# A change to a kernel

A Trainium2 kernel in Tile. Each change is traced through the code before it is run; then its result is given, and at the end why.

## The inputs

From the reference program:

~~~python
D_MODEL = 1024
BATCH = 1
SEQ = 2048
DEPTH = 1
CTX_LEN = 256
GRID_W = 64
MIX_WIDTH = 2 * D_MODEL
CONV_WIDTH = MIX_WIDTH // 2
SSM_WIDTH = MIX_WIDTH - CONV_WIDTH
CONV_TAPS = 31
CONV_PAD = CONV_TAPS // 2
SSM_GROUP = 16
SSM_GROUPS = SSM_WIDTH // SSM_GROUP
SSM_STATE = 64
DT_MIN = 1e-3
DT_MAX = 1e-1
EPS = 1e-6
IN_COLS = 3 * CONV_WIDTH + 2 * SSM_WIDTH
SPLITS = (CONV_WIDTH, 2 * CONV_WIDTH, 3 * CONV_WIDTH, 3 * CONV_WIDTH + SSM_WIDTH)
U_START = 3 * CONV_WIDTH
kernel_name = 'hybrid_conformer_s5_prefix_dit_layer'
_first_inputs = setup_inputs
_narrow_inputs = setup_inputs
~~~

The reference program's inputs, by name, type and shape:

~~~text
x: float32 [1, 2048, 1024]
c: float32 [1, 1024]
ctx: float32 [1, 256, 1024]
c_ctx: float32 [1024]
norm_g: float32 [1, 1024]
w_ada: float32 [1, 1024, 3072]
b_ada: float32 [1, 3072]
w_in: float32 [1, 1024, 5120]
conv_dw: float32 [1, 31, 1024]
conv_db: float32 [1, 1024]
conv_ln_g: float32 [1, 1024]
conv_ln_b: float32 [1, 1024]
ssm_a_re: float32 [1, 2, 64, 64]
ssm_a_im: float32 [1, 2, 64, 64]
ssm_log_dt: float32 [1, 2, 64]
ssm_b_re: float32 [1, 2, 64, 64, 16]
ssm_b_im: float32 [1, 2, 64, 64, 16]
ssm_c_re: float32 [1, 2, 64, 16, 64]
ssm_c_im: float32 [1, 2, 64, 16, 64]
ssm_d: float32 [1, 1024]
ssm_glu_w: float32 [1, 1024, 1024]
ssm_glu_b: float32 [1, 1024]
w_out: float32 [1, 2048, 1024]
final_g: float32 [1024]
~~~

## The kernel

This version passes the check below. Parts that the changes do not touch are left out, as marked.

~~~python
import math
from contextlib import ExitStack
import concourse.bass as bass
import concourse.tile as tile
from concourse import mybir
F32 = mybir.dt.float32
F32R = mybir.dt.float32r
I32 = mybir.dt.int32
AF = mybir.ActivationFunctionType
ALU = mybir.AluOpType
MUL, ADD, SUB = ALU.mult, ALU.add, ALU.subtract
P = 128
D = 1024
SEQ = 2048
CTX = 256
T = 8
NC_ = SEQ // T
NX = CTX // T
NCOL = NC_ + NX
KT = D // P
NB = SEQ // 512
GR = 64
GH = 16
TAPS = 31
PAD = TAPS // 2
GRIDW = 64
ROWS = SEQ // GRIDW
EPS = 1e-6
LN_QUARTER = ((), (0, 5, 8, 10), (0, 4, 7, 9), (0, 4, 7, 9))
H_LAST = (0, 2, 1, 3)
EARLY = 5
U_BEHIND = (1, 2, 4, 5, 6)
RATE = 4.8
GATES_AHEAD = 2
X_AT = (0, 3, 7, 9)
SQ_H = (0, 1)
MAGIC = 12582912.0
TWO_PI = 2.0 * math.pi
S_C, S_NG, S_BA, S_DW, S_DB, S_LG, S_LB, S_GB, S_D = 0, 16, 24, 48, 296, 304, 312, 320, 328
S_W = 344
C_ID, C_INV, C_POS, C_MASK, C_HPI, C_32, C_MAG = 0, 128, 256, 544, 560, 561, 562
C_W = 564
def _rsqrt(nc, pool, v, n, tag):
    it = pool.tile([P, n], I32, tag=f"{tag}i", name=f"{tag}i")
    y = pool.tile([P, n], I32, tag=f"{tag}y", name=f"{tag}y")
    p = pool.tile([P, n], F32, tag=f"{tag}p", name=f"{tag}p")
    nc.vector.tensor_scalar(it, v.bitcast(I32), 1, None, op0=ALU.logical_shift_right)
    nc.vector.tensor_scalar(y, it, -1.0, 1597463007.0, op0=MUL, op1=ADD)
    yf = y.bitcast(F32)
    for _ in range(3):
        nc.vector.scalar_tensor_tensor(p, yf, -0.5, yf, op0=MUL, op1=MUL)
        nc.vector.tensor_tensor(p, p, v, op=MUL)
        nc.vector.scalar_tensor_tensor(yf, p, 1.5, yf, op0=ADD, op1=MUL)
    return yf
class K:
    pass
def build(ctx: ExitStack, tc: tile.TileContext, ins: dict, out: bass.AP):
    nc = tc.nc
    DR = bass.MemoryType.DRAM
    PS = bass.MemoryType.PSUM
    const = ctx.enter_context(tc.tile_pool(name="const", bufs=1))
    dram = ctx.enter_context(tc.tile_pool(name="dram", bufs=1, space=DR))
    wp = ctx.enter_context(tc.tile_pool(name="wp", bufs=2))
    stage = ctx.enter_context(tc.tile_pool(name="stage", bufs=3))
    mm = ctx.enter_context(tc.tile_pool(name="mm", bufs=3, space=PS))
    parstack = ExitStack()
    par = parstack.enter_context(tc.tile_pool(name="par", bufs=1))
    tp = parstack.enter_context(tc.tile_pool(name="toe", bufs=1))
    u_d = [dram.tile([P, SEQ], F32, name=f"u_d{i}") for i in range(KT)]
    uc_d = [dram.tile([P, CTX], F32, name=f"uc_d{i}") for i in range(KT)]
    y_d = [dram.tile([P, SEQ], F32, name=f"y_d{i}") for i in range(KT)]
    sg_d = [dram.tile([P, SEQ], F32, name=f"sg_d{i}") for i in range(KT)]
    cg_d = [dram.tile([P, SEQ], F32, name=f"cg_d{i}") for i in range(KT)]
    cv_d = [dram.tile([P, SEQ], F32, name=f"cv_d{i}") for i in range(KT)]
    toe_d = [dram.tile([P, 240], F32, name=f"toe_d{i}") for i in range(GR // 4)]
    f_d = [dram.tile([P, 2, 4, P], F32, name=f"f_d{i}") for i in range(GR // 4)]
    gate_d = dram.tile([2, D], F32, name="gate_d")
    mix_d = [dram.tile([4, P, 16, P], F32, name=f"mix_d{i}") for i in range(NB)]
    cst = const.tile([P, C_W], F32, name="cst")
    nc.sync.dma_start(cst, ins["consts"])
    sml = const.tile([P, S_W], F32, name="sml")
# ... lines 82 to 87 left out
    lre = par.tile([P, GR, T], F32, name="lre")
    lim = par.tile([P, GR, T], F32, name="lim")
    mag8, frq, frh, frl, kbr, kbi = (par.tile([P, GR], F32, name=n)
                                     for n in ("mag8", "frq", "frh", "frl", "kbr", "kbi"))
    ada = const.tile([P, 16, 2], F32, name="ada")
    ga = const.tile([P, KT, 2], F32, name="ga")
# ... lines 94 to 98 left out
    def mm3(ps, wh, wl, rh, rl, first, end, link=False):
        i = nc.tensor.matmul(ps, wh, rh, start=first, stop=False)
        if (first or link) and last[0] is not None:
            tc.add_manual_dep(i.ins, last[0].ins.name, mybir.DependencyInfo(
                mybir.DependencyClass.NoSync, mybir.DependencyReason.DATA), reason="order")
        nc.tensor.matmul(ps, wh, rl, start=False, stop=False)
        last[0] = nc.tensor.matmul(ps, wl, rh, start=False, stop=end)
    hh, xraw = {}, {}
    vstack, tstack, xstack, hstack, pstack = (ExitStack() for _ in range(5))
    vp = vstack.enter_context(tc.tile_pool(name="vp", bufs=2))
    xbp = xstack.enter_context(tc.tile_pool(name="xb", bufs=2))
    hpool = {}
    for nb in (0, 1, 3):
        hpool[nb] = hstack.enter_context(tc.tile_pool(name=f"h{nb}", bufs=1, side="right"))
    tstack2 = ExitStack()
    gpp = tstack2.enter_context(tc.tile_pool(name="gpp", bufs=1, space=PS))
    nps = pstack.enter_context(tc.tile_pool(name="nps", bufs=2, space=PS))
    order = [None]
    def inorder(i):
        if order[0] is not None:
            tc.add_manual_dep(i.ins, order[0].ins.name, mybir.DependencyInfo(
                mybir.DependencyClass.NoSync, mybir.DependencyReason.DATA), reason="order")
        order[0] = i
    def load_x(nb):
        for k in range(KT):
            if nb == 2:
                xt = hpool[3].tile([P, 512], F32, tag=f"s{k}", name="xt")
            elif k < 7:
                xt = hpool[nb].tile([P, 512], F32, tag=f"s{8 + k}", name="xt")
            else:
                xt = xbp.tile([P, 512], F32, tag="x", bufs=6, name="xt")
            inorder(nc.sync.dma_start(xt, ins["x_t"][k * P:(k + 1) * P, nb * 512:(nb + 1) * 512]))
            xraw[k, nb] = xt
    def diag(rs, nt):
        dg = stage.tile([P, nt, P], F32, tag="sa", name="dg")
        st(dg, ident.unsqueeze(1).to_broadcast([P, nt, P]), float(D), rs.unsqueeze(2).to_broadcast([P, nt, P]),
           op0=MUL, op1=MUL)
        return dg
    def squares(xts, n, nb=None):
        if nb not in (2, 3):
            ss = nps.tile([P, n], F32, tag="ss", bufs=1, name="ss")
        for k in range(KT):
            if nb in SQ_H:
                sq = hpool[nb].tile([P, n], F32, tag=f"s{k}", name="sq")
            elif nb is not None and k == 0:
                sq = stage.tile([P, n], F32, tag="sa", name="sqa")
            else:
                sq = xbp.tile([P, n], F32, tag="sq", name="sq")
            act(sq, xts[k], AF.Square)
            if nb not in (2, 3):
                q = k % 4
                nc.tensor.matmul(ss[32 * q:32 * q + 32], inv[:, 0:32], sq, start=(k < 4), stop=(k >= 4),
                                 skip_group_check=True)
            elif k == 0:
                sc, one = sq, inv[:, 0:1]
            else:
                pt(sc, sc, sq, op=ADD)
        if nb not in (2, 3):
            sc, one = stage.tile([P, n], F32, tag="sa", name="ssc"), cst[:, C_32:C_32 + 1]
            act(sc, ss, AF.Copy)
        return sc, one
    def rms(tag, sums, n):
        nt = n // P
        sc, one = sums
        tm = nps.tile([P, nt], F32, tag="misc", bufs=1, name="sst")
        for i in range(nt):
            nc.tensor.matmul(tm[:, i:i + 1], sc[:, i * P:(i + 1) * P], one, start=True, stop=True)
        v = const.tile([P, nt], F32, tag="nv" + tag, name="nv")
        vs(v, tm, EPS, None, op0=ADD)
        rs = _rsqrt(nc, const, v, nt, "nr" + tag)
        rb = nps.tile([P, n], F32, tag="rb", name="rb")
        dg = diag(rs, nt)
        for i in range(nt):
            nc.tensor.matmul(rb[:, i * P:(i + 1) * P], inv, dg[:, i], start=True, stop=True)
        return rb
    def modulate(xts, rb, n, which, part_of):
        for k in range(KT):
            hi, lo = part_of(k)
            sh_ = ada[:, k, which:which + 1]
            st(xts[k], xts[k], ga[:, k, which:which + 1], rb, op0=MUL, op1=MUL)
            act(hi, xts[k], AF.Identity, bias=sh_)
            st(lo, xts[k], sh_, hi.bitcast(F32), op0=ADD, op1=SUB)
    def xs_of(nb):
        return [xraw[k, nb] for k in range(KT)]
    def part_of(nb):
        def f(k):
            hh[k, nb] = (hpool[nb].tile([P, 512], F32R, tag=f"s{2 * k}", name="hi"),
                         hpool[nb].tile([P, 512], F32R, tag=f"s{2 * k + 1}", name="lo"))
            return hh[k, nb]
        return f
    def weights(src, pool=wp, tag=""):
        raw = wp.tile([P, KT, P], F32, tag="wraw", bufs=1, name="wraw")
        nc.sync.dma_start(raw, src)
        return split(raw, pool, tag)
    def split(raw, pool=wp, tag=""):
        hi = pool.tile([P, KT, P], F32R, tag=f"whi{tag}", name="whi")
        lo = pool.tile([P, KT, P], F32R, tag=f"wlo{tag}", name="wlo")
        act(hi, raw, AF.Copy)
        pt(lo, raw, hi.bitcast(F32), op=SUB)
        return hi, lo
    def project(w, rhs, nb, ks=range(KT), ps=None):
        if ps is None:
            ps = mm.tile([P, 512], F32, tag="mm", name="ps")
        for k in ks:
            rh, rl = rhs[k, nb]
            mm3(ps, w[0][:, k], w[1][:, k], rh, rl, k == 0, k == KT - 1, k == ks[0])
        return ps
    def chain(m):
        tc.add_manual_dep(m.ins, last[0].ins.name, mybir.DependencyInfo(
            mybir.DependencyClass.NoSync, mybir.DependencyReason.DATA), reason="order")
    def w_in(ct):
        return weights(ins["w_in"][ct])
    late = K()
    def both(first, held, then):
        yield from first
        while held:
            yield glu(*held.pop())
        yield from then
    dlast = [None]
    def dv(i):
        if dlast[0] is not None:
            tc.add_manual_dep(i.ins, dlast[0].ins.name, mybir.DependencyInfo(
                mybir.DependencyClass.NoSync, mybir.DependencyReason.DATA), reason="order")
        dlast[0] = i
    def conv_tile(ct):
        v = vp.tile([P, SEQ], F32, tag="v", name="v")
        if ct < KT // 2:
            vq = v.rearrange("p (e c a) -> p a e c", e=2, a=T // 2)
            half = [v.rearrange("p (e r m) -> p e r m", e=2, m=GRIDW // 2)[:, e] for e in range(2)]
        else:
            vq = v.rearrange("p (c a e) -> p a e c", e=2, a=T // 2)
            half = [v.rearrange("p (m e w) -> p e m w", e=2, w=GRIDW)[:, e] for e in range(2)]
        return v, vq, half
    def glu_gate(vq, ps, nb):
        act(vq[:, nb], ps.rearrange("p (j c) -> p j c", j=2), AF.Sigmoid)
    def glu(vq, ps, nb):
        return vt(vq[:, nb], ps.rearrange("p (j c) -> p j c", j=2), vq[:, nb], op=MUL)
    def taps(ct, v, half):
        row = ct < KT // 2
        kw = sml[:, S_DW + TAPS * ct:S_DW + TAPS * (ct + 1)]
        M = GRIDW // 2 if row else ROWS // 2
        shp = [P, ROWS, M] if row else [P, M, GRIDW]
        q_shp = [P, ROWS, M + 1] if row else [P, M + 1, GRIDW]
        def at(t_, lo, hi):
            return t_[:, :, lo:hi] if row else t_[:, lo:hi, :]
        S_ = late.fir.tile(shp, F32, tag="S", name="fS")
        p_ = late.fps.tile(shp, F32, tag="P", name="fP")
        q_ = late.fir.tile(q_shp, F32, tag="Q", name="fQ")
        r_ = late.fps.tile(shp, F32, tag="R", name="fR")
# ... lines 248 to 251 left out
        nc.gpsimd.memset(at(q_, 0, 1), 0.0)
        yield vt(S_, half[0], half[1], op=ADD)
        late.fr = act(r_, S_, AF.Identity, scale=tap[2](0), bias=db[:, 1, ct:ct + 1])
        todo = [(n, acc, src, o, j) for n, (acc, src, js, o) in enumerate((
            (p_, half[0], range(-7, 8), 0), (q_, half[1], range(-7, 9), 1), (r_, S_, range(-7, 9), 0)))
            for j in sorted(js, key=abs)[1:]]
        rank = {}
        for x in todo:
            rank.setdefault(x[0], []).append(x)
        for i in range(15):
            for n in range(3):
                if i < len(rank[n]):
                    n, acc, src, o, j = rank[n][i]
                    lo_, hi_ = max(-o, -j), min(M, M - j)
                    yield st(at(acc, lo_ + o, hi_ + o), at(src, lo_ + j, hi_ + j), tap[n](j),
                             at(acc, lo_ + o, hi_ + o), op0=MUL, op1=ADD)
        if row:
            y = [v.rearrange("p (a e r b) -> p e r b a", a=T // 2, e=2, r=ROWS)[:, e] for e in range(2)]
            tk = [t_.rearrange("p r (b a) -> p r b a", a=T // 2) for t_ in (p_, r_, S_)]
            qk = [q_[:, :, i:i + M].rearrange("p r (b a) -> p r b a", a=T // 2) for i in range(2)]
        else:
            y = [v.rearrange("p (j m e b) -> p e m b j", j=T, m=M, e=2)[:, e] for e in range(2)]
            tk = [t_.rearrange("p m (b j) -> p m b j", j=T) for t_ in (p_, r_, S_)]
            qk = [q_[:, i:i + M, :].rearrange("p m (b j) -> p m b j", j=T) for i in range(2)]
        yield vt(y[0], tk[0], qk[0], op=ADD)
        yield vt(S_, p_, at(q_, 1, M + 1), op=ADD)
        yield vt(y[1], tk[1], tk[2], op=SUB)
        nc.sync.dma_start(cv_d[ct], v)
    def b_load(q):
        bq = late.fir.tile([P, 2, 16, GH], F32, tag="bq", name="bq")
        for i, nm in enumerate(("b_re", "b_im")):
            nc.sync.dma_start(bq[:, i], ins[nm][:, 16 * q:16 * q + 16, :])
        return bq
    def bbar(q, bq):
        g_ = slice(16 * q, 16 * q + 16)
        shp = [P, 16, GH]
        bb = late.fir.tile([P, 33, GH], F32, tag="bb", name="bb")
        tb = stage.tile(shp, F32, tag="sa", name="tb")
        bbr, bbn = bb[:, 0:16], bb[:, 16:32]
        nc.gpsimd.memset(bb[:, 32], 0.0)
        a, b = (t_[:, g_].unsqueeze(2).to_broadcast(shp) for t_ in (br, bi))
        dv(vt(bbr, bq[:, 0], a, op=MUL))
        dv(vt(tb, bq[:, 1], b, op=MUL))
        dv(vt(bbr, bbr, tb, op=SUB))
        dv(vt(bbn, bq[:, 0], b, op=MUL))
        dv(vt(tb, bq[:, 1], a, op=MUL))
        dv(st(bbn, bbn, -1.0, tb, op0=MUL, op1=SUB))
        return bb
    def toeplitz():
        for b4 in range(GR // 4):
            g0 = 4 * b4
            cc = late.fir.tile([P, 2, 4, GH], F32, tag="cc", bufs=2, name="cc")
            for i, nm in enumerate(("c_re", "c_im")):
                nc.sync.dma_start(cc[:, i], ins[nm][:, g0:g0 + 4, :])
            if b4 % 4 == 0:
                bq = b_load(b4 // 4)
            fs, sums = [], []
            for h in range(2):
                ff = tp.tile([P, 2, 2, T, GH], F32, tag="ff", bufs=2, name="ff")
                shp = [P, 2, T, GH]
                g_ = slice(g0 + 2 * h, g0 + 2 * h + 2)
                cr, ci = (cc[:, i, 2 * h:2 * h + 2].unsqueeze(2).to_broadcast(shp) for i in range(2))
                lr_, li_ = (l[:, g_].unsqueeze(3).to_broadcast(shp) for l in (lre, lim))
                for i, (p, q, op) in enumerate(((lr_, li_, SUB), (li_, lr_, ADD))):
                    pp = late.fir.tile(shp, F32, tag="pp", bufs=4, name="pp")
                    pt(ff[:, i], cr, p, op=MUL)
                    pt(pp, ci, q, op=MUL)
                    sums.append((ff[:, i], pp, op))
                fs.append(ff)
            yield
            if b4 % 4 == 0:
                bb = bbar(b4 // 4, bq)
            yield
            for f_, pp, op in sums:
                dv(vt(f_, f_, pp, op=op))
            for h in range(2):
                nc.sync.dma_start(f_d[b4][:, :, 2 * h:2 * h + 2], fs[h].rearrange("p i g j h -> p i g (j h)"))
            yield
            tz = gpp.tile([P, 512], F32, tag="g", name="tz")[:, 0:2 * P].rearrange("p (d q) -> p d q", d=2)
            first = True
            for d in range(2):
                for i in range(2):
                    for pr, par in ((0, 0), (0, 1), (1, 0), (1, 1)):
                        sl = slice(64 * par, 64 * par + 64)
                        q4, n = 2 * pr + par, 16 * i + 4 * (b4 % 4) + 2 * pr + d
                        m = nc.tensor.matmul(tz[32 * q4:32 * q4 + 32, d],
                                             bb[sl, n:n + 2, :].rearrange("p g h -> p (g h)"),
                                             fs[pr][sl, i, d].rearrange("p j h -> p (j h)"),
                                             start=(i == 0), stop=(i == 1), skip_group_check=True)
                        if first:
                            chain(m)
                        first = False
            last[0] = m
            yield
            tzs = late.fir.tile([P, 240], F32, tag="tzs", name="tzs")
# ... lines 347 to 351 left out
    def scan_in(ct, w, nbs):
        for nb in nbs:
            ps = project(w, hh, nb)
            us = stage.tile([P, 512], F32, tag="sa", name="us")
            act(us.rearrange("p (j c) -> p j c", j=2)[:, ::-1], ps.rearrange("p (j c) -> p j c", j=2), AF.Copy)
            nc.sync.dma_start(u_d[ct][:, (NB - 1 - nb) * 512:(NB - nb) * 512], us)
    def scan_in_ctx(ct, w):
        ps = mm.tile([P, CTX], F32, tag="mm", name="psc")
        for k in range(KT):
            mm3(ps, w[0][:, k], w[1][:, k], late.hch[:, k], late.hcl[:, k], k == 0, k == KT - 1)
        us = late.sp.tile([P, CTX], F32, tag="usc", bufs=4, name="usc")
        act(us.rearrange("p (j c) -> p j c", j=T)[:, ::-1], ps.rearrange("p (j c) -> p j c", j=T), AF.Copy)
        nc.sync.dma_start(uc_d[ct], us)
    gates = [(16 + ct, cg_d[ct]) for ct in range(KT)] + [(32 + ct, sg_d[ct]) for ct in range(KT)]
    def gate_tile(w, dst, nbs):
        for nb in nbs:
            ps = project(w, hh, nb)
            gs = stage.tile([P, 512], F32, tag="sa", name="gs")
            act(gs, ps, AF.Silu)
            nc.sync.dma_start(dst[:, nb * 512:(nb + 1) * 512], gs)
    def gate_tiles():
        for ct, dst in gates[:-2]:
            w = w_in(ct)
            for nb in range(NB):
                yield gate_tile(w, dst, (nb,))
        ws = [w_in(ct) for ct, _ in gates[-2:]]
        for nb in H_LAST:
            for w, (_, dst) in zip(ws, gates[-2:]):
                yield gate_tile(w, dst, (nb,))
    with tc.tile_pool(name="wa", bufs=4, side="right") as wap, \
            tc.tile_pool(name="st", bufs=1, side="right") as sp:
        are = sp.tile([P, GR], F32, name="are")
        aim = sp.tile([P, GR], F32, name="aim")
        ldt = sp.tile([P, GR], F32, name="ldt")
        inorder(nc.sync.dma_start(are, ins["a_re"]))
        inorder(nc.sync.dma_start(aim, ins["a_im"]))
        for d in range(2):
            inorder(nc.sync.dma_start(ldt[64 * d:64 * d + 64], ins["log_dt"][d:d + 1, :].broadcast_to([64, GR])))
        cxs = []
        for i in range(4):
            cr = xbp.tile([P, 2, CTX], F32, tag="x", bufs=6, name="cr")
# ... lines 393 to 395 left out
        for h in (1, 0):
            for k in range(KT):
                for c in range(2):
                    wa = hpool[3 if h else 1].tile([P, 512], F32, tag=f"s{2 * k + c}", name="wa")
# ... lines 400 to 403 left out
        for i, ct in enumerate([*range(24, 32), 8, 0, 24]):
            wa = wap.tile([P, KT, P], F32, tag="wa", name="wuc")
# ... lines 406 to 410 left out
        late.sp = sp
        sil = sp.tile([P, KT, 32], F32, name="sil")
# ... lines 413 to 415 left out
        def sm(dt=F32, tag=None):
            cnt[0] += 1
            return sp.tile([P, GR], dt, tag=tag or f"sm{cnt[0]}", name=f"sm{cnt[0]}")
# ... lines 419 to 440 left out
        vt(xr, are, dt_, op=MUL)
# ... lines 442 to 461 left out
        st(ra, n, -C1, phi, op0=MUL, op1=ADD)
        st(ra, n, -C2, ra, op0=MUL, op1=ADD)
        st(r, n, -C3, ra, op0=MUL, op1=ADD)
        vs(r, r, -3.1415925, 3.1415925, op0=ALU.max, op1=ALU.min)
        sn, cs, sh = sm(), sm(), sm()
        act(sn, r, AF.Sin)
        act(sh, r, AF.Sin, scale=0.5)
        act(cs, r, AF.Abs)
        act(cs, cs, AF.Sin, scale=-1.0, bias=hpi)
        lr1, lr, li = sm(), sm(), sm()
        vt(lr1, em1, cs, op=MUL)
        vt(sh, sh, sh, op=MUL)
        st(lr1, sh, -2.0, lr1, op0=MUL, op1=ADD)
        vs(lr, lr1, 1.0, None, op0=ADD)
        vt(li, mag, sn, op=MUL)
        f8, rh = sm(), sm()
        IH = 1.2734375
        IL = T / TWO_PI - IH
        vs(rh, ra, MAGIC / 512.0, MAGIC / 512.0, op0=ADD, op1=SUB)
        vt(ra, ra, rh, op=SUB)
        vs(f8, rh, IH, None, op0=MUL)
        vs(t0, f8, MAGIC, MAGIC, op0=ADD, op1=SUB)
        vt(f8, f8, t0, op=SUB)
        vs(t0, rh, IL, None, op0=MUL)
        st(t0, ra, IH + IL, t0, op0=MUL, op1=ADD)
        st(t0, n, -C3 * T / TWO_PI, t0, op0=MUL, op1=ADD)
        vt(f8, f8, t0, op=ADD)
        vs(t0, f8, MAGIC, MAGIC, op0=ADD, op1=SUB)
        vt(f8, f8, t0, op=SUB)
        nc.vector.tensor_copy(frq, f8)
        vs(frh, f8, 768.0, 768.0, op0=ADD, op1=SUB)
        vt(frl, f8, frh, op=SUB)
        c8, s8 = sm(), sm()
        act(s8, f8, AF.Sin, scale=6.283185)
        act(c8, f8, AF.Abs)
        act(c8, c8, AF.Sin, scale=-6.283185, bias=hpi)
        den = sm()
        br = tp.tile([P, GR], F32, name="br")
        bi = tp.tile([P, GR], F32, name="bi")
        vt(den, are, are, op=MUL)
        vt(t0, aim, aim, op=MUL)
        vt(den, den, t0, op=ADD)
        nc.vector.reciprocal(den, den)
        vt(br, lr1, are, op=MUL)
        vt(t0, li, aim, op=MUL)
        vt(br, br, t0, op=ADD)
        vt(br, br, den, op=MUL)
        vt(bi, li, are, op=MUL)
        vt(t0, lr1, aim, op=MUL)
        vt(bi, bi, t0, op=SUB)
        vt(bi, bi, den, op=MUL)
        kr, ki = sm(), sm()
        vt(kr, lr, c8, op=MUL)
        vt(t0, li, s8, op=MUL)
        vt(kr, kr, t0, op=ADD)
        vt(ki, li, c8, op=MUL)
        vt(t0, lr, s8, op=MUL)
        vt(ki, ki, t0, op=SUB)
        vt(kbr, kr, br, op=MUL)
        vt(t0, ki, bi, op=MUL)
        vt(kbr, kbr, t0, op=SUB)
        vt(kbi, kr, bi, op=MUL)
        vt(t0, ki, br, op=MUL)
        vt(kbi, kbi, t0, op=ADD)
        rbc = rms("c", squares(cxs, CTX), CTX)
        ba = sml[:, S_BA:S_BA + 16].rearrange("p (i c) -> p i c", c=4)
        for h in (1, 0):
            adps = (nps if h else mm).tile([P, 512], F32, tag="misc" if h else "mm", bufs=1 if h else 3, name="adps")
            for k in range(KT):
                for c in range(2):
                    nc.tensor.matmul(adps[32 * c:32 * c + 32], sil[:, k], was[h, k, c],
                                     start=(k == 0), stop=(k == KT - 1), skip_group_check=True)
            adc = stage.tile([64, 512], F32, tag="sa", name="adc")
            act(adc, adps[0:64], AF.Copy)
            adt = nps.tile([P, 4, 64], F32, tag="misc", bufs=1, name="adt")
            for c in range(4):
# ... lines 538 to 546 left out
        late.hch = vp.tile([P, KT, CTX], F32R, tag="v", name="hch")
        late.hcl = vp.tile([P, KT, CTX], F32R, tag="v", name="hcl")
        modulate(cxs, rbc, CTX, 1, lambda k: (late.hch[:, k], late.hcl[:, k]))
        rbs = {0: rms("x", sums, 512)}
        def ctx_in(cts):
            for ct in cts:
                scan_in_ctx(ct, w0 if ct == 0 else split(uws[ct]))
        def modulated(nb):
            modulate(xs_of(nb), rbs[nb], 512, 0, part_of(nb))
            if nb + 1 < NB:
                rbs[nb + 1] = rms("x", squares(xs_of(nb + 1), 512, nb + 1), 512)
# ... lines 558 to 560 left out
        pw = [tp.tile([P, GR, T], F32, tag="ff", bufs=2, name="pw") for i in range(2)]
        tw = sp.tile([P, GR, 4], F32, name="tw")
# ... lines 563 to 566 left out
        for w in (2, 4):
# ... lines 568 to 572 left out
            st(l2i, xr_, 2.0, xi_, op0=MUL, op1=MUL)
            a = l2r.unsqueeze(2).to_broadcast([P, GR, w])
            b = l2i.unsqueeze(2).to_broadcast([P, GR, w])
            vt(pw[0][:, :, w:2 * w], pw[0][:, :, 0:w], a, op=MUL)
            vt(tw[:, :, 0:w], pw[1][:, :, 0:w], b, op=MUL)
# ... lines 578 to 584 left out
        db = vp.tile([P, 2, KT], F32, tag="db", bufs=1, name="db")
        comb = vp.tile([P, KT, 16], F32, tag="comb", bufs=1, name="comb")
# ... lines 587 to 594 left out
        wu = vp.tile([P, 2, KT, P], F32R, tag="v", name="wu")
        act(wu[:, 0], uws[10], AF.Copy)
        pt(wu[:, 1], uws[10], wu[:, 0].bitcast(F32), op=SUB)
    hpool[2] = hstack.enter_context(tc.tile_pool(name="h2", bufs=1, side="right", reuse_waits="tile"))
    silg = const.tile([P, KT], F32, name="silg")
    act(silg, sml[:, S_C:S_C + 16:2], AF.Silu)
    def gate_rows(k):
        for c in range(2):
            r = 64 * (k % 2) + 32 * c
            wg = stage.tile([P, 512], F32, tag="sa", name="wag")
            nc.sync.dma_start(wg, ins["w_ada"][k * P:(k + 1) * P, 2048 + c * 512:2560 + c * 512])
            nc.tensor.matmul(gps[r:r + 1], silg[:, k:k + 1], wg, start=(k < 2), stop=(k >= KT - 2),
                             skip_group_check=True)
    modulated(2)
    modulated(3)
    gps = gpp.tile([P, 512], F32, tag="g", name="gps")
# ... lines 611 to 617 left out
    def gate_out():
        for i in range(2):
            for c in range(2):
                gr = stage.tile([1, 512], F32, tag="sa", name="gr")
                g_ = act(gr, gps[64 * i + 32 * c:64 * i + 32 * c + 1], AF.Copy)
                tc.add_manual_dep(g_.ins, late.fr.ins.name, mybir.DependencyInfo(
                    mybir.DependencyClass.NoSync, mybir.DependencyReason.DATA), reason="order")
                nc.sync.dma_start(gate_d[i:i + 1, c * 512:(c + 1) * 512], gr)
    xstack.close()
    pstack.close()
    with tstack, tc.tile_pool(name="fir", bufs=1, reuse_waits="tile") as late.fir, \
            tc.tile_pool(name="firps", bufs=1, space=PS, reuse_waits="tile") as late.fps:
        late.fr, late.gated = None, False
        toe = toeplitz()
        fir, held, due = [taps(0, v, half)], [], [0.0]
        def drain():
            for i in fir[0]:
                dv(i)
        def beside():
# ... lines 637 to 640 left out
            for m in (n // 2, n - n // 2):
                for _ in range(m):
                    i = next(fir[0], None)
                    if i is None:
                        break
                    dv(i)
                while held:
                    dv(glu(*held.pop()))
            if late.fr is not None and not late.gated:
                late.gated = True
                gate_out()
        u = 1
        for i in range(1, KT):
# ... lines 654 to 668 left out
            for nb in range(NB):
                ps = project(w, hh, nb)
                beside()
                held.append((vq, ps, nb))
            before = fir[0]
            due[0] = 0.0
            fir[0] = both(before, held, taps(i, v, half))
        for _ in toe:
            pass
# ... lines 678 to 689 left out
    with tc.tile_pool(name="st0", bufs=1, reuse_waits="tile") as s0p, \
            tc.tile_pool(name="ss", bufs=2, reuse_waits="tile") as s2p, tc.tile_pool(name="ss1", bufs=1, reuse_waits="tile") as s1p, \
            tc.tile_pool(name="ssps", bufs=1, space=PS, reuse_waits="tile") as sps:
        G = 2
        NBL = GR // G
        shp = [P, G, T, GH]
        KBs, blk = {}, {}
        def load(b):
            k = blk[b] = K()
            k.U = s2p.tile([P, G, NX + NC_ + NX], F32, tag="U", bufs=3, name="U")
# ... lines 700 to 706 left out
            if b % 2 == 0:
                B_ = [par.tile([P, 4, GH], F32, tag=f"B{i}", name=f"B{i}") for i in range(2)]
                for t_, nm in zip(B_, ("b_re", "b_im")):
                    nc.sync.dma_start(t_, ins[nm][:, G * b:G * b + 4, :])
                KBs[b // 2] = B_
        def load_out(b):
            k = blk[b]
            h2 = slice((b % 2) * G, (b % 2) * G + G)
            k.F = s2p.tile([P, 2, G, P], F32, tag="F", name="F")
            nc.sync.dma_start(k.F, f_d[b // 2][:, :, h2])
            k.M = s2p.tile([P, G, P], F32, tag="M", name="M")
            for g in range(G):
                gg = G * b + g
                tv = toe_d[gg // 4][32 * (gg % 4):32 * (gg % 4) + GH]
                nc.sync.dma_start(k.M[:, g], bass.AP(tv.tensor, tv.offset, [[GH, T], [240, GH], [1, P]]))
        def inputs(b):
# ... lines 723 to 725 left out
            if b % 2 == 0:
                B_ = KBs[b // 2]
                KB = KBs[b // 2] = [par.tile([P, 4, GH], F32, tag=f"KB{i}", bufs=2, name=f"KB{i}") for i in range(2)]
                kt = par.tile([P, 4, GH], F32, tag="kt", name="kt")
# ... lines 730 to 737 left out
            KB = KBs[b // 2]
            l = [t_[:, gs_].unsqueeze(3).to_broadcast(shp) for t_ in (lre, lim)]
            a = [t_[:, h2].unsqueeze(2).to_broadcast(shp) for t_ in KB]
            X = tp.tile([P, 2, G, T, GH], F32, tag="ff", bufs=2, name="X")
            X = [X[:, i] for i in range(2)]
            xp = par.tile(shp, F32, tag="xp", name="xp")
# ... lines 744 to 749 left out
            et = mm.tile([P, G, 2, P], F32, tag="mm", name="et")
            for g in range(G):
                for i in range(2):
                    m = nc.tensor.transpose(et[:, g, i], X[i][:, g].rearrange("p j h -> p (j h)"), ident)
                    if g == 0 and i == 0:
                        chain(m)
            last[0] = m
            k = blk[b]
            k.E = tp.tile([P, G, 2, P], F32, tag="ff", bufs=2, name="E")
            late.e = act(k.E, et, AF.Copy)
        def frame(b):
            g0, k = G * b, blk[b]
            sn = k.sn = s2p.tile([P, G, NCOL], F32, tag="sn", name="sn")
            cs = k.cs = s2p.tile([P, G, NCOL], F32, tag="cs", name="cs")
# ... lines 764 to 772 left out
        def chunk_states(b):
            k = blk[b]
            S = sps.tile([P, 3, 512], F32, tag="S", name="S")
# ... lines 776 to 778 left out
            for d in range(2):
                for i in range(2):
                    o = (2 * d + i) * NCOL
                    c0 = 0
                    while c0 < NCOL:
                        c1 = min(NCOL, (o + c0) // 512 * 512 + 512 - o)
                        for g in range(G):
                            h_ = slice(64 * g, 64 * g + 64)
                            first = m is None
                            m = nc.tensor.matmul(Sf[h_, o + c0:o + c1], k.E[:, d, i, h_], seq[g][d][:, c0:c1],
                                                 start=True, stop=True, skip_group_check=True)
                            if first:
                                chain(m)
# ... lines 792 to 795 left out
        def turn_in(b):
            k = blk[b]
            tt = k.tt = [s0p.tile([P, G, NCOL], F32, tag=f"t{i}", name=f"t{i}") for i in range(4)]
            vt(tt[0], k.Sr, k.cs, op=MUL)
            vt(tt[1], k.Si, k.sn, op=MUL)
            vt(tt[2], k.Sr, k.sn, op=MUL)
            vt(tt[3], k.Si, k.cs, op=MUL)
            vt(tt[0], tt[0], tt[1], op=ADD)
            vt(tt[2], tt[2], tt[3], op=SUB)
        def recur(b):
            g0, k, tt = G * b, blk[b], blk[b].tt
            L = NCOL - 1
            for src, dst in ((tt[0], tt[1]), (tt[2], tt[3])):
                for d in range(2):
                    nc.vector.tensor_tensor_scan(dst[:, d, 0:L], mag8[:, g0 + d:g0 + d + 1].to_broadcast([P, L]),
                                                 src[:, d, 0:L], 0.0, op0=MUL, op1=ADD)
            Or, Oi = (tt[i][:, :, NX - 1:NX - 1 + NC_] for i in (1, 3))
            c_, s_ = k.cs[:, :, NX:NCOL], k.sn[:, :, NX:NCOL]
            q0, q1 = tt[0][:, :, 0:NC_], tt[2][:, :, 0:NC_]
            H = k.H = [s1p.tile([P, G, NC_], F32, tag=f"H{i}", name=f"H{i}") for i in range(2)]
            vt(q0, Or, c_, op=MUL)
            vt(q1, Oi, s_, op=MUL)
            vt(H[0], q0, q1, op=ADD)
            vt(q0, Oi, c_, op=MUL)
            vt(q1, Or, s_, op=MUL)
            vt(H[1], q0, q1, op=SUB)
        def readout(b):
            k = blk.pop(b)
            Y = sps.tile([P, G, 512], F32, tag="Y", name="Y")[:, :, 0:NC_]
            for g in range(G):
                m = nc.tensor.matmul(Y[:, g], k.M[:, g], k.U[:, g, NX:NCOL], start=True, stop=False,
                                     skip_group_check=True)
                if g == 0:
                    chain(m)
            for i in range(2):
                for d in range(2):
                    for g in range(G):
                        h_ = slice(64 * g, 64 * g + 64)
                        hs = k.H[i][h_, d, ::-1] if d else k.H[i][h_, d]
                        m = nc.tensor.matmul(Y[:, g], k.F[h_, i, d], hs, start=False, stop=(i == 1 and d == 1),
                                             skip_group_check=True)
            last[0] = m
            ys = stage.tile([P, G, NC_], F32, tag="sa", name="ys")
            late.ys[b] = act(ys, Y, AF.Copy)
            for g in range(G):
                gg = G * b + g
                r0 = (gg % 8) * GH
                nc.sync.dma_start(y_d[gg // 8][r0:r0 + GH].rearrange("h (j c) -> j h c", j=T), ys[:, g])
        late.ys = {}
        load(0)
        load_out(0)
        inputs(0)
        frame(0)
        chunk_states(0)
        load(1)
        inputs(1)
        for b in range(NBL):
            if b + 1 < NBL:
                frame(b + 1)
                load_out(b + 1)
            next(tiles)
            if b > 0:
                readout(b - 1)
            turn_in(b)
            if b + 2 < NBL:
                load(b + 2)
            if b + 1 < NBL:
                chunk_states(b + 1)
            if b % (NBL // GATES_AHEAD) != NBL // GATES_AHEAD // 2:
                next(tiles)
            if b + 2 < NBL:
                inputs(b + 2)
            recur(b)
        readout(NBL - 1)
    hstack.close()
    parstack.close()
    ystack = ExitStack()
    rpool = [ystack.enter_context(tc.tile_pool(name=n, bufs=1, side="right", reuse_waits="tile"))
             for n in ("y0", "gw0", "gw1", "y1")]
    mrp = ctx.enter_context(tc.tile_pool(name="mr", bufs=2, reuse_waits="tile"))
    lp = ctx.enter_context(tc.tile_pool(name="lx", bufs=1, reuse_waits="tile"))
    lps = ctx.enter_context(tc.tile_pool(name="lnps", bufs=1, space=PS, reuse_waits="tile"))
    ops = ctx.enter_context(tc.tile_pool(name="ops", bufs=3, space=PS, reuse_waits="tile"))
    gp = ystack.enter_context(tc.tile_pool(name="gl", bufs=2, reuse_waits="tile"))
    yy = {}
    def slot(i, shape, name):
        return [rpool[i // 4].tile(shape, F32R, tag=f"{n}{i}", name=name + n) for n in ("h", "l")]
    def mixed(nb, k):
        return mix_d[nb].rearrange("t p k q -> p t k q")[:, :, k, :]
    def part(hi, lo, raw, src, eng=vt):
        nc.sync.dma_start(raw, src)
        act(hi, raw, AF.Copy)
        eng(lo, raw, hi.bitcast(F32), op=SUB)
    fixed, tail = [False], {}
    def seq(e, i):
        if fixed[0]:
            if e in tail:
                behind(i, tail[e])
            tail[e] = i
        return i
    def behind(i, j):
        tc.add_manual_dep(i.ins, j.ins.name, mybir.DependencyInfo(
            mybir.DependencyClass.NoSync, mybir.DependencyReason.DATA), reason="order")
    def ld(dst, src_):
        return seq("SP", nc.sync.dma_start(dst, src_))
    def ac(*a_, **k_):
        return seq("ACT", act(*a_, **k_))
    def ve(*a_, **k_):
        return seq("DVE", vt(*a_, **k_))
    y2s = {}
    def y_load(nb, p):
        y2 = y2s[nb, p] = mrp.tile([P, 2, 512], F32, tag="mr", name="y2")
        for i in range(2):
            ld(y2[:, i], y_d[2 * p + i][:, nb * 512:(nb + 1) * 512])
    def places(nb, p):
        hi2, lo2 = slot((12 if nb % 2 else 0) + p, [P, 2, 512], "y")
        for i in range(2):
            yy[2 * p + i, nb] = (hi2[:, i], lo2[:, i])
        return hi2, lo2
    def gelu(y_, hi, lo):
        g_ = ac(y_, y_, AF.Gelu_apprx_tanh)
        ac(hi, y_, AF.Copy)
        ve(lo, y_, hi.bitcast(F32), op=SUB)
        return g_
    def activated(nb, p):
        gelu(y2s.pop((nb, p)), *places(nb, p))
    def layer_norm(nb):
        sl = slice(nb * 512, nb * 512 + 512)
        xs = []
        for ct in range(KT):
            if ct % 2 == 0:
                x2 = wp.tile([P, 2, 512], F32, tag="whi" if ct < 4 else "wlo", name="lx")
            ld(x2[:, ct % 2], cv_d[ct][:, sl])
            xs.append(x2[:, ct % 2])
        sm_ = lp.tile([P, 512], F32, tag="ls", name="lsum")
# ... lines 931 to 934 left out
        mu = lps.tile([P, 512], F32, tag="mu", name="mu")
        m = last[0] = chained(nc.tensor.matmul(mu, inv, sm_, start=True, stop=True))
        sq_ = lp.tile([P, 512], F32, tag="ls", name="lsq")
        for ct in range(KT):
# ... lines 939 to 941 left out
            else:
                s_ = stage.tile([P, 512], F32, tag="sa", name="ls")
# ... lines 944 to 946 left out
        va = lps.tile([P, 4], F32, tag="va", name="va")
        for i in range(4):
            m = nc.tensor.matmul(va[:, i:i + 1], sq_[:, i * P:(i + 1) * P], inv[:, 0:1], start=True, stop=True)
            if i == 0:
                chain(m)
        last[0] = m
        vv = const.tile([P, 4], F32, tag="nvx", name="vv")
# ... lines 954 to 956 left out
        def gate(p):
            gt = wp.tile([P, 2, 512], F32, tag="wraw", bufs=1, name="lg")
            for i in range(2):
                ld(gt[:, i], cg_d[2 * p + i][:, sl])
            return gt
        gt = gate(0)
        yield
        rb = lps.tile([P, 512], F32, tag="mu", name="rb")
        for i in range(4):
            m = nc.tensor.matmul(rb[:, i * P:(i + 1) * P], inv, dg[:, i], start=True, stop=True)
            if i == 0:
                chain(m)
# ... lines 969 to 984 left out
    def chained(m):
        chain(m)
        return m
    wo, wr = {}, {}
    def w_load(i):
        k = (i + 8) % 16
        wr[i] = wp.tile([P, 1024], F32, tag="whi" if i // 2 % 2 else "wlo", name="wor")
        ld(wr[i], ins["w_out"][k * P:(k + 1) * P, :])
    def w_split(i):
        raw = wr.pop(i)
        hi, lo = wo[(i + 8) % 16] = slot(i, [P, 1024], "wo")
        ac(hi, raw, AF.Copy)
        ve(lo, raw, hi.bitcast(F32), op=SUB)
    def mix_in(t_, hf):
        mr = mrp.tile([P, 8, P], F32, tag="mr", name="mr")
        ld(mr, mix_d[t_ // 4][t_ % 4][:, 8 * hf:8 * hf + 8])
        return mr
    def split_mix(mr, hf):
        mh = lp.tile([P, 8, P], F32R, tag=f"lx{2 * hf + 1}", name="mh")
        ml = lp.tile([P, 8, P], F32R, tag=f"lx{2 * hf}", name="ml")
        ac(mh, mr, AF.Copy)
        ve(ml, mr, mh.bitcast(F32), op=SUB)
        return mh, ml
    gw, lns = [], [layer_norm(nb) for nb in range(NB)]
    gts, yfs = {}, {}
    def gate_in(n):
        gts[n] = gp.tile([P, 512], F32, tag="gg", bufs=3, name="gg")
        ld(gts[n], sg_d[n % KT][:, n // KT * 512:(n // KT + 1) * 512])
    def gate_y(n):
        yf = yfs[n] = gp.tile([P, 512], F32, tag="yf", bufs=3, name="yf")
        hi, lo = yy[n % KT, n // KT]
        ve(yf, hi.bitcast(F32), lo.bitcast(F32), op=ADD)
        ve(yf, yf, gts.pop(n), op=MUL)
    def gated(n, ps):
        nb, ct = n // KT, n % KT
        sg = gp.tile([P, 512], F32, tag="gsg", name="gsg")
        ac(sg, ps, AF.Sigmoid, bias=sml[:, S_GB + ct:S_GB + ct + 1])
        yf = yfs.pop(n)
        ve(yf, yf, sg, op=MUL)
        ld(mixed(nb, KT + ct), yf.rearrange("p (t q) -> p t q", q=P))
    gbc = lp.tile([P, 1024], F32, name="gbc")
    mrs, ms = [None, None], {}
    def bias_in(src_):
        late.row = wp.tile([P, 1024], F32, tag="wraw", bufs=1, name="grow")
        ld(late.row, src_.broadcast_to([P, 1024]))
    def bias_add():
        ve(gbc, gbc, late.row, op=ADD)
    def ln():
        next(lns[0])
# ... lines 1034 to 1047 left out
    aside[24] += [bias_add, lambda: bias_in(ins["b_gate"])]
    aside[25] += [lambda: ms.__setitem__(1, split_mix(mrs[0], 1)), lambda: ms.__setitem__(0, split_mix(mrs[1], 0))]
    aside[26] += [bias_add]
    for n, todo in ((24, (0, 1)), (25, (2,)), (26, (3, 4)), (27, (5, 6)), (28, (7,)), (29, (8,)), (30, (9, 10)),
# ... lines 1052 to 1058 left out
    raws = [rpool[0].tile([P, 2, 512], F32, tag=f"l{p + 1}", name="yr") for p in range(3)]
    raws.append(wp.tile([P, 2, 512], F32, tag="wraw", bufs=1, name="yr"))
    for k in range(KT - 1):
        nc.sync.dma_start(raws[k // 2][:, k % 2], y_d[k][:, 0:512])
    for p in range(3):
        behind(gelu(raws[p], *places(0, p)), late.ys[NBL - 3] if p else late.e)
    hi2, lo2 = places(0, 3)
    behind(gelu(raws[3][:, 0], hi2[:, 0], lo2[:, 0]), late.ys[NBL - 3])
    for ct in range(KT):
        hi, lo = slot(4 + ct, [P, KT, P], "gw")
        raw = rpool[3].tile([P, KT, P], F32, tag=f"{'hl'[ct % 2]}{12 + ct // 2}", name="gwr")
        part(hi, lo, raw, ins["glu_w"][ct])
        gw.append((hi, lo))
    pss = [(mm if ct < 3 else ops).tile([P, 512], F32, tag="mm", name="ps") for ct in range(EARLY)]
    for ct in range(EARLY):
        project(gw[ct], yy, 0, range(KT - 1), pss[ct])
    nc.sync.dma_start(raws[3][:, 1], y_d[KT - 1][:, 0:512])
    fixed[0] = True
    for n in range(3):
        gate_in(n)
# ... lines 1079 to 1087 left out
    for n in range(NB * KT):
        ct, nb = n % KT, n // KT
        if n < EARLY:
            ps = project(gw[ct], yy, nb, [KT - 1], pss[ct])
        else:
            ps = project(gw[ct], yy, nb, ps=(mm if n % 2 else ops).tile([P, 512], F32, tag="mm", name="ps"))
# ... lines 1094 to 1098 left out
        for f in aside[n]:
            f()
    fixed[0] = False
    ystack.close()
    with tc.tile_pool(name="op", bufs=2, reuse_waits="tile") as op:
        ov = out.rearrange("(c j) d -> j c d", j=T)
        xv = ins["x"].rearrange("(c j) d -> j c d", j=T)
        def row(t_):
            return t_ // 2, slice((t_ % 2) * P, (t_ % 2 + 1) * P)
        def evacuate(i, cs_, ps, xt, sq):
            n = cs_.stop - cs_.start
            tm = stage.tile([P, 512], F32, tag="sa", name="tm")[:, 0:n]
            vt(tm, ps, gbc[:, cs_], op=MUL)
            vt(xt[:, cs_], tm, xt[:, cs_], op=ADD)
            act(tm, xt[:, cs_], AF.Square, accum_out=sq[:, i:i + 1])
        def finish(t_, cols, xt, sq):
            for i in range(2, len(cols)):
                vt(sq[:, 0:1], sq[:, 0:1], sq[:, i - 1:i], op=ADD)
            vt(sq[:, 0:1], sq[:, 0:1], sq[:, len(cols) - 1:len(cols)], op=ADD)
            vs(sq[:, 0:1], sq[:, 0:1], 1.0 / D, EPS, op0=MUL, op1=ADD)
            rs = _rsqrt(nc, op, sq[:, 0:1], 1, "ors")
            if t_ < 15:
                st(xt, xt, rs, fg, op0=MUL, op1=MUL)
                nc.sync.dma_start(ov[row(t_)[0], row(t_)[1], :], xt)
                return
            act(xt[:, 0:512], late.gx[:, 0:512], AF.Identity, scale=rs)
            vs(xt[:, 512:1024], late.gx[:, 512:1024], rs, None, op0=MUL)
            nc.scalar.dma_start(ov[row(t_)[0], row(t_)[1], 0:512], xt[:, 0:512])
            nc.sync.dma_start(ov[row(t_)[0], row(t_)[1], 512:1024], xt[:, 512:1024])
        fg = op.tile([P, 1024], F32, bufs=1, name="fg")
        nc.sync.dma_start(fg, ins["final_g"].broadcast_to([P, 1024]))
        for t_ in range(16):
            pool = mm if t_ % 2 == 0 else ops
            cols = [slice(0, 512), slice(512, 1024)] if t_ < 15 else [slice(0, 512), slice(512, 768), slice(768, 1024)]
            pss = [pool.tile([P, 512], F32, tag="mm", name="pso")[:, 0:c.stop - c.start] for c in cols]
            xt = op.tile([P, 1024], F32, tag="ox", name="ox")
            nc.sync.dma_start(xt, xv[row(t_)[0], row(t_)[1], :])
            sq = op.tile([P, 3], F32, tag="osq", name="osq")
            parts = {}
            def product(k8, i):
                mh, ml = parts[k8]
                for k in range(8):
                    w = wo[8 * k8 + k]
                    mm3(pss[i], mh[:, k], ml[:, k], w[0][:, cols[i]], w[1][:, cols[i]],
                        k8 == 1 and k == 0, k8 == 0 and k == 7, k == 0)
            for k8 in (1, 0):
                if t_ == 0:
                    parts[k8] = ms[k8]
                else:
                    parts[k8] = split_mix(mrs[1 - k8], k8)
                if 0 < t_ < 15:
                    mrs[1 - k8] = mix_in(t_ + 1, k8)
                if t_ < 15:
                    for i in range(2):
                        product(k8, i)
                        if k8 == 0:
                            evacuate(i, cols[i], pss[i], xt, sq)
                        if t_ < 12 and 4 * (t_ % 4) + 2 * (1 - k8) + i in LN_QUARTER[t_ // 4 + 1]:
                            next(lns[t_ // 4 + 1])
            if t_ == 15:
                for i in range(3):
                    product(1, i)
                    product(0, i)
                    evacuate(i, cols[i], pss[i], xt, sq)
                    if i == 0:
                        late.gx = wp.tile([P, 1024], F32, tag="wraw", bufs=1, name="gx")
                    vt(late.gx[:, cols[i]], xt[:, cols[i]], fg[:, cols[i]], op=MUL)
            finish(t_, cols, xt, sq)
_INS = ['x', 'x_t', 'ctx_t', 'w_ada', 'w_in', 'glu_w', 'w_out', 'final_g', 'b_gate', 'a_re', 'a_im', 'log_dt',
        'b_re', 'b_im', 'c_re', 'c_im', 'smalls', 'consts']
def _layout(i):
    import numpy as np
    def chan(v, n):
        return np.asarray(v).reshape(n, P).T
    a = {}
    a['x'] = np.asarray(i['x'])[0]
    a['x_t'] = np.asarray(i['x'])[0].reshape(NC_, T, D).transpose(2, 1, 0).reshape(D, SEQ)
    a['ctx_t'] = np.asarray(i['ctx'])[0].reshape(NX, T, D).transpose(2, 1, 0).reshape(D, CTX)
    a['w_ada'] = np.asarray(i['w_ada'])[0]
    a['w_in'] = np.asarray(i['w_in'])[0].reshape(KT, P, 40, P).transpose(2, 1, 0, 3)
    a['glu_w'] = np.asarray(i['ssm_glu_w'])[0].reshape(KT, P, KT, P).transpose(2, 1, 0, 3)
    a['w_out'] = np.asarray(i['w_out'])[0]
    a['final_g'] = np.asarray(i['final_g']).reshape(1, D)
    a['b_gate'] = np.asarray(i['b_ada'])[:, 2 * D:]
    for n in ('re', 'im'):
        a['a_' + n] = np.asarray(i['ssm_a_' + n])[0].reshape(2, GR // 2, 2, 64).transpose(2, 3, 1, 0).reshape(P, GR)
        a['b_' + n] = (np.asarray(i['ssm_b_' + n])[0].reshape(2, GR // 2, 2, 64, GH).transpose(2, 3, 1, 0, 4)
                       .reshape(P, GR, GH))
        a['c_' + n] = (np.asarray(i['ssm_c_' + n])[0].reshape(2, GR // 2, 2, GH, 64).transpose(2, 4, 1, 0, 3)
                       .reshape(P, GR, GH))
    a['log_dt'] = np.asarray(i['ssm_log_dt'])[0].reshape(2, GR // 2, 2).transpose(2, 1, 0).reshape(2, GR)
    sml = np.zeros((P, S_W), np.float32)
    sml[:, S_C:S_C + 16:2] = chan(i['c'], 8)
# ... lines 1192 to 1214 left out
def kernel(**inputs):
    import numpy as np
    import concourse.bacc as bacc
    from concourse.bass_utils import run_bass_kernel_spmd
    nc = bacc.Bacc("TRN2", target_bir_lowering=False, num_devices=1)
    lay = _layout(inputs)
    arrays, ins = {}, {}
    for name in _INS:
        arr = lay[name]
        arrays[f"in_{name}"] = arr
        ins[name] = nc.dram_tensor(f"in_{name}", arr.shape, mybir.dt.from_np(arr.dtype), kind="ExternalInput").ap()
    out = nc.dram_tensor("out_0", (SEQ, D), F32, kind="ExternalOutput").ap()
    with tile.TileContext(nc, schedule_with_timeline_sim=True) as tc, ExitStack() as ctx:
        build(ctx, tc, ins, out)
    r = run_bass_kernel_spmd(nc, [arrays], core_ids=[0])
    return r.results[0]["out_0"].reshape(1, SEQ, D)
~~~

## The check

Each version is built for the chip and then run in the instruction-level simulator with its race detector on. The run must end, and the outputs must be finite and agree with the reference within bounds. A version can fail by a data race, a semaphore race, a deadlock, NaN or inf, wrong values, a read of memory that it has not written, or a refusal by the build. The simulator fills memory that was never written with NaN and refuses most reads of bytes that still belong to an earlier tile. Tile gives a tile its slot at its first write; tiles of one tag take their slots in the order in which the code first writes them, while other ready work may be reordered; a deadlock over slots is found when the kernel is built.

## Change 1, to the kernel above

~~~diff
--- before.py
+++ after.py
@@ -286,7 +286,7 @@
         g_ = slice(16 * q, 16 * q + 16)
         shp = [P, 16, GH]
         bb = late.fir.tile([P, 33, GH], F32, tag="bb", name="bb")
-        tb = stage.tile(shp, F32, tag="sa", name="tb")
+        tb = late.fir.tile(shp, F32, tag="tb", name="tb")
         bbr, bbn = bb[:, 0:16], bb[:, 16:32]
         nc.gpsimd.memset(bb[:, 32], 0.0)
         a, b = (t_[:, g_].unsqueeze(2).to_broadcast(shp) for t_ in (br, bi))
@@ -496,8 +496,8 @@
         act(c8, f8, AF.Abs)
         act(c8, c8, AF.Sin, scale=-6.283185, bias=hpi)
         den = sm()
-        br = tp.tile([P, GR], F32, name="br")
-        bi = tp.tile([P, GR], F32, name="bi")
+        br = vp.tile([P, GR], F32, bufs=1, name="br")
+        bi = vp.tile([P, GR], F32, bufs=1, name="bi")
         vt(den, are, are, op=MUL)
         vt(t0, aim, aim, op=MUL)
         vt(den, den, t0, op=ADD)
@@ -835,7 +835,7 @@
                         m = nc.tensor.matmul(Y[:, g], k.F[h_, i, d], hs, start=False, stop=(i == 1 and d == 1),
                                              skip_group_check=True)
             last[0] = m
-            ys = stage.tile([P, G, NC_], F32, tag="sa", name="ys")
+            ys = s1p.tile([P, G, NC_], F32, tag="ys", name="ys")
             late.ys[b] = act(ys, Y, AF.Copy)
             for g in range(G):
                 gg = G * b + g
@@ -1148,9 +1148,16 @@
                     parts[k8] = split_mix(mrs[1 - k8], k8)
                 if 0 < t_ < 15:
                     mrs[1 - k8] = mix_in(t_ + 1, k8)
+                if t_ == 0 and k8 == 0:
+                    for k in range(8):
+                        for i in range(2):
+                            w = wo[k]
+                            mm3(pss[i], ms[0][0][:, k], ms[0][1][:, k], w[0][:, cols[i]], w[1][:, cols[i]],
+                                False, k == 7, True)
                 if t_ < 15:
                     for i in range(2):
-                        product(k8, i)
+                        if t_ > 0 or k8 == 1:
+                            product(k8, i)
                         if k8 == 0:
                             evacuate(i, cols[i], pss[i], xt, sq)
                         if t_ < 12 and 4 * (t_ % 4) + 2 * (1 - k8) + i in LN_QUARTER[t_ // 4 + 1]:
~~~

### Trace

1. Diff, in order.
 - `bbar`: `tb`, [P,16,16] F32 = 1024 B, moves from `stage` tag "sa" (3 slots) to `late.fir` tag "tb" (1 slot).
 - `br`, `bi`, 256 B each, move from `tp` to `vp` with `bufs=1`.
 - `readout`: `ys`, [P,2,256] F32 = 2048 B, moves from `stage` (3 slots) to `s1p` tag "ys" (1 slot).
 - Output loop: for `t_ == 0`, `k8 == 0`, the two `product` calls become one loop with `k` outside and `i` inside, issued before the evacuations.

2. `tb`. Is `late.fir` open when `bbar` runs? `toe = toeplitz()` stands inside the `with` that opens `late.fir`, and `bq`, `bb` come from the same pool. The operands stay in SBUF, and the instructions remain VectorE `vt`/`st`.

3. `tb` has one slot and four lives (b4 = 0, 4, 8, 12). Within a life it is written with bq[:,1]*b, read by the SUB, written with bq[:,1]*a, and read by the last `st`. All of these go through `dv`, in program order. The next life's write waits only for that last `st`, 4 toeplitz blocks earlier in the chain. Could that wait close a cycle? It points backward along the `dv` chain, so no.

4. `br`, `bi`. Writers: `vt(br, lr1, are, op=MUL)` and the following lines, before any reader. Readers printed: the `kbr`/`kbi` products, and `bbar` through the closure. `bbar` last runs at b4 = 12, inside `toe`, which `for _ in toe: pass` exhausts. Is `vp` still live then? `conv_tile` takes `v` from `vp` and the taps read `db` from `vp` over the same stretch. The closing of `vstack` is not printed; it cannot precede the taps that fill `v`. In the scan phase, `inputs` is partly left out; the printed parameters kept for that phase include `kbr`, `kbi` from `par`, and no printed line there names `br` or `bi`.

5. Do the new tags collide in `vp`? Its tags are "v", "db", "comb"; the new tiles carry their own names as tags. `bufs=1` gives 256 B each, so while `tp` and `vp` are both open the sum is unchanged.

6. Space in the fir phase, per partition. Right: four h pools of 16 tags × 2048 = 131072. Left:
 - const: about 2272+1376+128+64+32+256 = 4128; wp: 4096+8192+8192 = 20480; stage: 6144. Together 30752.
 - par: 4096+1536, plus B 512, KB 1024, kt 256, xp 1024 = 8448. tp: 4096.
 - vp: 16384+64+512+512 = 17472.
 - fir: S 4096, Q 17·64·4 = 4352, bq 2048, bb 2112, cc 1024, pp 4096, tzs 960, tb 1024 = 19712.
 Left sum 80480, total 211552. The Trainium skill's SBUF page gives 224 KiB less 16 KiB, which is about 208 KiB. The visible sum leaves about 1,200.

7. Space in the scan phase.
 - Left base: 30752+8448+4096 = 43296 (tp without br, bi).
 - st0: 4 × 2·288·4 = 9216. ss: U 3×2560 = 7680, sn and cs 4×2304 = 9216, F 2×2048 = 4096, M 2×1024 = 2048, together 23040. ss1: H 4096 plus ys 2048 = 6144.
 Sum 43296+38400+131072 = 212768. That is under about 212,800 by less than 100 B. Before the change the same sum was 211232, so net growth is 1536, and the 512 B taken out of `tp` is what makes the visible total fit. Tiles in left-out lines (`frame`, `inputs`, `load`, the const lines) could use more than that. A hidden full-width temporary of 2304 B is excluded, since the earlier slack was only about 1,600. A small one is not excluded. This remains a risk rather than a finding.

8. `ys` data flow. `act(ys, Y, AF.Copy)` writes it; two DMAs per block read `ys[:, g]`. With one slot, block b's ACT copy waits for both DMAs of block b-1. Trip 0: the slot is free. Trip 1: it waits for DMAs into y_d[0]. Trip 31: it waits for the DMAs of block 30. Could block 30's DMAs wait for block 31's copy? They need only their own `ys`, and the SP loads around them wait on tiles released by earlier blocks. No backward edge appears in the printed code.

9. The handle `late.ys[NBL - 3]` is block 29's ACT instruction, used by `behind` for gelu calls. Those gelus read y_d[2..6], filled by blocks up to 27. Copies 30 and 31 do not depend on a gelu through a tile, so the NoSync edges keep pointing backward.

10. `s1p` closes after `readout(NBL-1)`, while the DMA of the last `ys` may be in flight. The left pools opened next, `mrp`, `lp` and `gp`, carry `reuse_waits="tile"`, and Tile tracks the DMA as an accessor of `ys`. That orders any reuse.

11. Output loop at `t_ == 0`. For `k8 == 1`, `product(1,0)` and `product(1,1)` run with first = True only at k = 0, opening one group in each of `pss[0]` and `pss[1]`. Each tile is 2 KiB, a whole PSUM bank. For `k8 == 0` the new loop alternates the two with first = False. Does alternating spoil the accumulation? The Trainium skill's PSUM page says a clearing matmul affects only its own bank. No start=True falls in between, so both groups keep their bits and add.

12. Operands and counts. Old: `wo[8*0+k]`, parts[0] = `ms[0]`, end at k = 7. New: `wo[k]`, `ms[0][0][:, k]`, `ms[0][1][:, k]`, end at k = 7. There are 16 `mm3` calls in both. Per bank the order of k and of the three products is unchanged, so the sums are the same. `product` for `t_ == 0` is skipped only when `k8 == 0`, so nothing is added twice or lost.

13. Order. link = True chains each triple's first matmul to `last[0]`, the previous triple. k outermost needs wo[0] first for both columns; these splits were traced before the loop in w_split, so no wait looks forward. Evacuations follow all 16 triples, and Tile makes each wait for its bank's last matmul. `next(lns[1])` at `t_ == 0` fires only for index 0 (k8 = 1, i = 0), outside the new loop. The outer names `k`, `w`, `i` are reused, but `product` and `evacuate` bind their own.

14. Weighing. No race, stale read or slot cycle follows from the printed lines. The riskiest new access is the single-slot `ys` write against block b-1's DMAs, closed by Tile's release of `ys` on all its readers. The alternating accumulation is closed by its False start flag and separate banks. The remaining doubt is the scan-phase space, less than 100 B under the limit before unseen tiles, which would end in a build refusal. The forecast is a pass.

Verdict before the run: it passes the check (chance of passing: 77 in 100).

### Result

The version passed the check.

## Why change 1 passed

A near version deadlocked:

~~~text
DeadlockException: Deadlock detected!
Tile xp_5483 (needed by I-5485, InstTensorTensor from kernel.py::745) is waiting for a slot of tag 'xp' (without tag= or offset=, a tile's tag is its name) of pool 'par' (bufs=1); all of that tag's slots are held by xp_5435.
Tile B0_6182 (needed by I-6184, InstDMACopy from kernel.py::710) is waiting for a slot of tag 'B0' (without tag= or offset=, a tile's tag is its name) of pool 'par' (bufs=1); all of that tag's slots are held by B0_5871.
[cut]
~~~

From that version to this one:

~~~diff
--- before.py
+++ after.py
@@ -287,5 +287,5 @@
         shp = [P, 16, GH]
         bb = late.fir.tile([P, 33, GH], F32, tag="bb", name="bb")
-        tb = late.fir.tile(shp, F32, tag="pp", bufs=4, name="tb")
+        tb = late.fir.tile(shp, F32, tag="tb", name="tb")
         bbr, bbn = bb[:, 0:16], bb[:, 16:32]
         nc.gpsimd.memset(bb[:, 32], 0.0)
~~~

The place that could most easily have broken is `tb` in `bbar`, which is called while `toeplitz` holds products waiting to be summed. For each `b4`, the loops over `h` and `i` write four `pp` tiles, filling all four slots of tag "pp". Each is freed only by `dv(vt(f_, f_, pp, op=op))`, which stands after `bb = bbar(b4 // 4, bq)`.

This version keeps `tb = late.fir.tile(shp, F32, tag="tb", name="tb")`, so `tb` never competes with those four. Its only slot waits for the last reader of the previous `tb`, earlier in the `dv` chain.

The near version differs only in giving `tb` the tag "pp" with `bufs=4`. At `b4 == 0` it is the fifth tile: it needs a `pp` slot, the slot needs a summing `vt`, and `dv` chains that `vt` behind `bbar`'s instructions, the first of which writes `bbr` and the second `tb`. That is a closed cycle.

The printed message names `xp` and `B0` of pool `par`, both scan-phase tiles, and then is cut. They are likely stalled behind the unfinished toeplitz work; the `tb` entry is not shown.

That a tile gets its slot at its first write is stated under "The check"; that the slot is held until the tile's last access is read from the message's "slots are held by" and from the code.

On a chip. No chip run of this version is shown, and a pass in the simulator leaves that open.

The trace in hindsight. The forecast was right. Step 3 decided it: the one slot of "tb" waits only for the preceding life's last `st`, backward on the `dv` chain. It did not mention that all four `pp` slots are held at that moment, which is why a separate tag matters. 

The result settles the space doubt of step 7 as far as the build goes, and the single-slot `ys` of step 8. Step 4 rested partly on left-out lines, for the closing of `vstack` and readers of `br` and `bi`; step 13 did for the `w_split` calls, and step 7 for unseen tiles.

To carry over. When a scratch tile's tag changes, count which tiles of that tag are still live at its first write, and check that the instruction freeing one is not chained behind the scratch tile's own writer.
